# A change to a kernel

A Trainium2 kernel in raw Bass. Each change is traced through the code before it is run; then its result is given, and at the end why.

## The inputs

From the reference program:

~~~python
D_MODEL = 1024
BATCH = 1
SEQ = 1024
DEPTH = 2
CHUNK = 64
N_EVEN = (DEPTH + 1) // 2
N_ODD = DEPTH // 2
A_HEADS = 8
A_KV_HEADS = 2
A_HEAD_DIM = 64
A_WINDOW = 128
A_WIN_CHUNKS = A_WINDOW // CHUNK
ROPE_THETA = 10000.0
B_HEADS = 4
B_HEAD_DIM = 128
B_CONV = 4
NORM_EPS = 1e-6
C_WIDTH = D_MODEL
C_HEADS = 4
C_BLOCK = C_WIDTH // C_HEADS
C_CONV = 4
C_EXP = 8.0
N_GROUPS = 4
EXPERTS_PER_GROUP = 8
N_EXPERTS = N_GROUPS * EXPERTS_PER_GROUP
TOP_K_INNER = 2
D_EXPERT = 512
MOE_BLOCK = 128
DN_ALPHA = (2.0 * DEPTH) ** 0.25
DN_BETA = (8.0 * DEPTH) ** -0.25
LN_EPS = 1e-5
A_Q = A_HEADS * A_HEAD_DIM
A_KV = A_KV_HEADS * A_HEAD_DIM
B_W = B_HEADS * B_HEAD_DIM
HYB_IN = A_Q + 2 * A_KV + 4 * B_W + 2 * B_HEADS
HYB_MIX = A_Q + B_W
HYB_SPLITS = [A_Q, A_Q + A_KV, A_Q + 2 * A_KV, A_Q + 2 * A_KV + 3 * B_W,
              A_Q + 2 * A_KV + 4 * B_W, A_Q + 2 * A_KV + 4 * B_W + B_HEADS]
kernel_name = "hybrid_swa_deltanet_rglru_hmoe"
F32 = jnp.float32
~~~

The reference program's inputs, by name, type and shape:

~~~text
x: float32 [1, 1024, 1024]
positions: int32 [1, 1024]
hyb_w_in: float32 [1, 1024, 2824]
hyb_sinks: float32 [1, 8]
hyb_conv_w: float32 [1, 4, 1536]
hyb_a_log: float32 [1, 4]
hyb_dt_bias: float32 [1, 4]
hyb_norm_g: float32 [1, 128]
hyb_w_out: float32 [1, 1024, 1024]
rec_w_in: float32 [1, 1024, 2048]
rec_conv_w: float32 [1, 4, 1024]
rec_conv_b: float32 [1, 1024]
rec_w_a: float32 [1, 4, 256, 256]
rec_b_a: float32 [1, 1024]
rec_w_x: float32 [1, 4, 256, 256]
rec_b_x: float32 [1, 1024]
rec_lambda: float32 [1, 1024]
rec_w_out: float32 [1, 1024, 1024]
moe_rg_w: float32 [2, 1024, 4]
moe_rg_b: float32 [2, 4]
moe_re_w: float32 [2, 1024, 32]
moe_re_b: float32 [2, 32]
moe_w_gate: float32 [2, 32, 1024, 512]
moe_w_up: float32 [2, 32, 1024, 512]
moe_w_down: float32 [2, 32, 512, 1024]
ln_g: float32 [2, 2, 1024]
ln_b: float32 [2, 2, 1024]
~~~

## The kernel

This version passes the check below. Parts that the changes do not touch are left out, as marked.

~~~python
from contextlib import ExitStack
import numpy as np
import concourse.bass as bass
from concourse import mybir
from concourse.alu_op_type import AluOpType as ALU
ACT = mybir.ActivationFunctionType
F32 = mybir.dt.float32
F32R = mybir.dt.float32r
I32 = mybir.dt.int32
BF16 = mybir.dt.bfloat16
AX = mybir.AxisListType.X
P = 128
SEQ = 1024
# ... lines 14 to 19 left out
CONV = 4
# ... lines 21 to 24 left out
EXPERTS = GROUPS * PER_GROUP
ROUTES = GROUPS + EXPERTS
F = 512
FC = F // P
OVERFLOW = 18
TABLE = EXPERTS + OVERFLOW + 2
BLOCKS = EXPERTS + 2 * OVERFLOW + 2
STATIC, LIGHT = 4, 14
L = P // 2
NOBODY = 1 << 20
PIECE = 2048
RAW, EARLY, SPLIT = 6, 3, 4
# ... lines 37 to 42 left out
    return sum(kind in kinds for kind in KIND[:n])
C_ID, C_UTRI, C_USTRICT, C_ONES = 0, P, 2 * P, 3 * P
C_AMASK = 4 * P
C_IOTA = C_AMASK + P
C_INV = C_IOTA + P
# ... lines 48 to 54 stand in the diff
    c = np.zeros((P, N_CONST), np.float32)
    p = np.arange(P)
    i, j = p[:, None], p[None, :]
    c[:, C_ID:C_ID + P] = i == j
    c[:, C_UTRI:C_UTRI + P] = i <= j
# ... lines 60 to 65 left out
    c[:, C_INV] = np.where(p % A_HD < half, -1.0, 1.0) * inv[p % half]
    for t in range(2 * NT):
        c[:, C_TOKEN + 3 * t] = t * P
        c[:, C_TOKEN + 3 * t + 1] = p + 1
        c[:, C_TOKEN + 3 * t + 2] = t % NT * P
# ... lines 71 to 76 stand in the diff
        self.eng, self.sem, self.base, self.n = eng, sem, base, 0
    def link(self, ins):
        self.n += 1
        ins.then_inc(self.sem, 1)
        self.eng.wait_ge(self.sem, self.base + self.n)
def program(nc, a, out):
    ctx = ExitStack()
    with ctx:
        def sb(name, shape, dt=F32, scope=ctx):
            return scope.enter_context(nc.sbuf_tensor(name, shape, dt))
# ... lines 87 to 91 left out
        def sem(name):
            stage_sems.append(nc.alloc_semaphore(name))
            return stage_sems[-1]
# ... lines 95 to 100 left out
        ps = ctx.enter_context(nc.psum_tensor("ps", [P, 8, HALF], F32))
# ... lines 102 to 105 left out
        cst = sb("cst", [P, N_CONST])
# ... lines 107 to 111 left out
        m = Machine(nc, a, sb, sb_both, sem, ps, h, h_r, hT, hT_r, hT_b, cst, rows, gates, src_idx, dst_idx, ctl, h_dram, y_dram)
# ... lines 113 to 119 left out
        for layer in range(2):
# ... lines 121 to 128 left out
            with experts:
                raw = sb(f"raw{layer}", [P, EARLY, PIECE], scope=experts)
                landed = [sem(f"landed{layer}{slot}") for slot in range(RAW)]
                route = Route(m, layer, experts)
# ... lines 133 to 135 left out
class Machine:
    def __init__(self, nc, a, sb, sb_both, sem, ps, h, h_r, hT, hT_r, hT_b, cst, rows, gates, src_idx, dst_idx, ctl, h_dram, y_dram):
        self.nc, self.a, self.sb, self.sem = nc, a, sb, sem
        self.sb_both, self.h_r, self.hT_r, self.hT_b = sb_both, h_r, hT_r, hT_b
        self.ps, self.h, self.hT, self.cst, self.rows = ps, h, hT, cst, rows
        self.gates, self.src_idx, self.dst_idx, self.ctl = gates, src_idx, dst_idx, ctl
        self.h_dram, self.y_dram = h_dram, y_dram
    def c(self, at, n=P):
        return self.cst[:, at:at + n]
# ... lines 145 to 156 left out
    nc, a, sb, sem = m.nc, m.a, m.sb, m.sem
# ... lines 158 to 183 left out
def project(m, qT, kT, v_tok, z, bkq, bkq_r, vb, vb_r, beta, g_raw):
    nc, a, sb, sem, ps, hT = m.nc, m.a, m.sb, m.sem, m.ps, m.hT
    scope = ExitStack()
    with scope:
# ... lines 188 to 200 left out
        raw = sb("raw", [P, 2, CONV - 1 + SEQ], scope=scope)
# ... lines 202 to 222 left out
        with nc.Block() as block:
            @block.sync
            def _(sp):
# ... lines 226 to 235 left out
                sp.dma_start(m.cst[:], a["cst"]).then_inc(s_in, 16)
# ... lines 237 to 239 left out
                def turn_halves(n):
# ... lines 241 to 243 left out
                    for b in range(4):
                        to, of = SUB * b, SUB * (b ^ 1)
                        sp.dma_start(sq[to:to + SUB, n % 2, :], raw[of:of + SUB, n % 2, CONV - 1:]).then_inc(s_rot[n % 2], 16)
# ... lines 247 to 305 left out
            def _(act):
                steps = Steps(act, s_act)
                def take_w(n):
# ... lines 309 to 311 left out
                    act.activation(w_hi(n), w_ch[:, n % 2], ACT.Copy).then_inc(w_taken, 1)
                for t in range(NT):
                    if t % 2 == 0:
# ... lines 315 to 319 left out
                        for chunks, high in x_hi_parts:
                            act.activation(high[:, :, cols], hT[:, chunks, cols], ACT.Copy).then_inc(x_taken, 1)
# ... lines 322 to 325 left out
                    act.activation(small[:, t, :], ps[:, t % 4, P:P + 8], ACT.Copy).then_inc(evac, 1)
# ... lines 327 to 345 left out
                for n in range(N_CH):
# ... lines 347 to 351 left out
                    else:
# ... lines 353 to 356 left out
                        act.activation(raw[:, n % 2, CONV - 1:].rearrange("p (u f) -> p u f", u=2), out, ACT.Copy).then_inc(evac, 1)
# ... lines 358 to 375 left out
            def _(v):
                steps = Steps(v, s_dve)
                steps.link(v.memset(eps[:], NORM_EPS))
                v.memset(raw[:, :, 0:CONV - 1], 0.0).then_inc(zero, 1)
# ... lines 380 to 382 left out
                for q in range(4):
                    cols = slice(2 * q * P, 2 * (q + 1) * P)
                    v.wait_ge(proj, 2 * q + 2)
                    for k, (chunks, high) in enumerate(x_hi_parts):
                        v.wait_ge(x_taken, 2 * q + k + 1)
                        take_low(v, x_lo[:, chunks, cols], hT[:, chunks, cols], high[:, :, cols]).then_inc(x_split, 1)
# ... lines 389 to 428 left out
                def finish_tile(n):
                    kind, i = ORDER[n]
                    both = ps[:, 4 + 2 * (n % 2):6 + 2 * (n % 2), :]
                    if kind == "r":
                        v.wait_ge(s_rot[n % 2], 64 * (1 + sum(KIND[b] == "r" for b in range(n % 2, n, 2))))
                        dst = qT[:, i, :] if i < 4 else kT[:]
                        steps.link(v.tensor_tensor(dst, raw[:, n % 2, CONV - 1:], cos, ALU.mult))
                        steps.link(v.tensor_tensor(tmp, sq[:, n % 2, :], sin, ALU.mult))
                        v.tensor_tensor(dst, dst, tmp, ALU.add).then_inc(fin, 1)
                    else:
                        v.wait_ge(post, ahead(n, "qkv") + 1)
                        v.tensor_tensor(vb[:, :, i, :], both.rearrange("p u (t f) -> p (u t) f", f=P),
                                        beta[:, :, i:i + 1].to_broadcast([P, NT, P]), ALU.mult).then_inc(fin, 1)
# ... lines 442 to 444 left out
                def divide(n):
                    kind, i = ORDER[n]
                    kq = int(kind == "q")
                    dst = bkq[:, kq, i, :]
# ... lines 449 to 475 left out
        self.banks_read, self.queries_scaled, self.scratch = banks_read, queries_scaled, scratch
# ... lines 477 to 479 left out
def delta_keys(m, block, scope, v_tok, v_back, s_v, bkq, kbg, kg, attnT, beta, g_raw, Gc, glast, at_dram, bt_dram, s_sys, joins, inverse):
    nc, sb, sem, ps = m.nc, m.sb, m.sem, m.ps
    H, C = B_HEADS, P // 2
# ... lines 483 to 493 left out
    bank = lambda b: ps[:, b, :].rearrange("p (h w) -> p h w", w=P)
    col = lambda x: x[:, :, None].to_broadcast([P, H, P])
    span = lambda t: slice(t * P, (t + 1) * P)
    @block.tensor
    def _(pe):
        pe.matmul(ps[:, 0, 0:NT * H], m.c(C_UTRI), g_raw[:].rearrange("p t h -> p (t h)"),
                  start=True, stop=True).then_inc(summed, 1)
        pe.transpose(ps[0:NT * H, 7, 0:P], beta[:].rearrange("p t h -> p (t h)"), m.c(C_ID)).then_inc(b_turned, 1)
# ... lines 502 to 529 left out
    def _(act):
        act.wait_ge(b_turned, 1)
        act.activation(bT[:], ps[0:NT * H, 7, 0:P], ACT.Copy).then_inc(bt_out, 1)
        act.wait_ge(gc_out, 1)
        act.activation(bg[:], Gc[:], ACT.Exp).then_inc(bg_exp, 1)
        for t in range(NT):
# ... lines 536 to 547 left out
            act.activation(ends[:, j], g[:, :, P - 1], ACT.Copy).then_inc(gexp, 1)
# ... lines 549 to 566 left out
    def _(v):
# ... lines 568 to 572 left out
        def last_gap(t):
            v.wait_ge(gexp, t + 1)
            v.tensor_tensor(kgs[:, t % 2], ends[:, t % 2], Gc[:, t], ALU.subtract).then_inc(diff, 1)
        last_gap(0)
        v.wait_ge(bg_out, 1)
        for t in range(NT):
# ... lines 579 to 582 left out
            v.tensor_tensor(kg[:, t], bank(4 * j + 3), col(kgs[:, j]), ALU.mult).then_inc(keys_out, 1)
# ... lines 584 to 606 left out
def keys_and_attention(m, qT, kT, v_tok, bkq, kbg, kg, attnT, beta, g_raw, Gc, glast, at_dram, bt_dram, s_sys, joins, inverse):
    nc, sb, sem, ps, hT = m.nc, m.sb, m.sem, m.ps, m.hT
    scope = ExitStack()
    C = P // 2
    with scope:
# ... lines 612 to 617 left out
        s_dve, s_v, before = sem("att_dve"), sem("att_v_back"), sem("att_v_zero")
        sunk, shared, spread, share_out = (sem(f"att_{x}") for x in ("sunk", "shared", "spread", "share_out"))
        sink, below = m.rows[:, R_SINK:R_SINK + 8], mx[:, 0, 4, :]
        raw = lambda t: ps[:, 2 * (t % 2):2 * (t % 2) + 2, :].rearrange("p b (h w) -> p (b h) w", w=P)
        with nc.Block() as block:
# ... lines 623 to 743 left out
            def _(act):
                def exps(t):
# ... lines 746 to 749 left out
                    for hd in range(A_HEADS):
                        src = raw(t)[:, hd] if t else s[:, 0, hd]
# ... lines 752 to 756 left out
                def copy_p(t):
# ... lines 758 to 760 left out
                    act.activation(pT[:, t % 2].rearrange("p h w -> p (h w)"), ps[:, 4:6, :].rearrange("p b f -> p (b f)"),
                                   ACT.Copy).then_inc(p_out, 1)
                def copy_share(t):
# ... lines 764 to 768 left out
                    act.activation(share[:, t % 2, :], ps[:, 7, :], ACT.Copy).then_inc(share_out, 1)
# ... lines 770 to 776 left out
class Inverse:
    def __init__(self, m, scope, at_dram, bt_dram, t_dram, s_sys, s_inv):
        sb, sem = m.sb, m.sem
# ... lines 780 to 790 left out
    def load(self, sp):
        sp.wait_ge(self.written, 16 * NT * P // SUB)
        sp.dma_start(self.A[:], self.at_dram.rearrange("h t b j i -> (h t b) j i")).then_inc(self.loaded, 16)
# ... lines 794 to 831 left out
        self.both = space[:, :, 0:2].rearrange("p j n h w -> p j (n h) w")
# ... lines 833 to 846 left out
def delta_net(m, z, bkq, vb, kbg, kg, attnT, beta, glast, joins, w_out):
    nc, sb, sem, ps, hT = m.nc, m.sb, m.sem, m.ps, m.hT
    scope = ExitStack()
    H = B_HEADS
    PAIRS = NT // 2
    with scope:
# ... lines 853 to 867 left out
        bank = lambda b: ps[:, b, :].rearrange("p (h w) -> p h w", w=P)
        head = lambda b, hd: ps[:, b, hd * P:(hd + 1) * P]
        col = lambda x: x[:, :, None].to_broadcast([P, H, P])
# ... lines 871 to 883 left out
        with nc.Block() as block:
# ... lines 885 to 1052 left out
            def _(act):
                act.wait_ge(zeroed, 1)
                act.wait_ge(s_norm, 16)
                def copy_uw(t):
# ... lines 1057 to 1061 left out
                    act.activation(u[:, j], bank(TB(t)), ACT.Copy).then_inc(uw_out, 1)
# ... lines 1063 to 1072 left out
                def copy_y(t):
                    act.wait_ge(y_turned, t + 1)
                    act.activation(hT[:, 4:8, span(t)], bank(YB), ACT.Copy, scale=norm_g[:, 0:1]).then_inc(y_done, 1)
# ... lines 1076 to 1083 left out
def recurrent(m, gate, gate_r, w_first):
    nc, a, sb, sem, ps, hT = m.nc, m.a, m.sb, m.sem, m.ps, m.hT
    scope = ExitStack()
    with scope:
# ... lines 1088 to 1100 left out
        raw = gate[:, 5:KC, :].rearrange("p c s -> p (c s)")[:, 0:2 * (CONV - 1 + SEQ)].rearrange("p (j s) -> p j s", j=2)
# ... lines 1102 to 1109 left out
        N = 2 * KC
        ROWS = {1: (0,), 2: (1,), 3: (2, 3), 4: (4,), 5: (5, 6), 6: (7,)}
        with nc.Block() as block:
# ... lines 1113 to 1166 left out
            def _(act):
                def take_w(n):
                    if n >= 2:
                        act.wait_ge(s_w[n % 2], 16 * (n // 2))
                    act.activation(w_hi[:, n % 2], w_ch[:, n % 2], ACT.Copy).then_inc(w_taken, 1)
                def take_branch(hd):
# ... lines 1173 to 1180 left out
                    for kt in range(2):
                        act.activation(branch[hd][kt], xr[:, 2 * hd + kt, :], ACT.Copy).then_inc(ax_taken, 1)
# ... lines 1183 to 1185 left out
                    act.activation(ax_hi[:, hd % 2], w_ax[:, :, hd], ACT.Copy).then_inc(ax_taken, 1)
                take_w(0)
                for c in range(KC):
                    act.activation(x_hi[:, c, :], hT[:, c, :], ACT.Copy).then_inc(x_taken, 1)
# ... lines 1190 to 1193 left out
                for n in range(KC):
# ... lines 1195 to 1197 left out
                    act.activation(raw[:, n % 2, CONV - 1:].rearrange("p (u f) -> p u f", u=2),
                                   ps[:, 2 * (n % 2):2 * (n % 2) + 2, :], ACT.Copy).then_inc(evac, 1)
# ... lines 1200 to 1227 left out
            def _(v):
                steps = Steps(v, s_dve)
                v.memset(raw[:, :, 0:CONV - 1], 0.0).then_inc(zero, 1)
# ... lines 1231 to 1257 left out
                for n in range(KC):
                    v.wait_ge(evac, n + 1)
                    dst = xr[:, n, :]
# ... lines 1261 to 1313 left out
class LayerNorm:
# ... lines 1315 to 1341 left out
    def shift(self, pool, t):
# ... lines 1343 to 1346 left out
        sb = lambda x, shape: m.sb(f"{x}_rt{layer}", shape, scope=scope)
# ... lines 1348 to 1351 left out
        self.rank = sb("rank", [P, 2, NT])
        self.one = sb("one", [P, 2, NT, EXPERTS])
        self.seen = sb("seen", [P, EXPERTS])
def mix_and_route(m, layer, raw, landed, y, route, half_there):
    nc, a, sb, sem, ps, h, hT, cst = m.nc, m.a, m.sb, m.sem, m.ps, m.h, m.hT, m.cst
    scope = ExitStack()
    n_ = lambda x: f"{x}_o{layer}"
    with scope:
# ... lines 1360 to 1373 left out
        both = sb(n_("both"), [P, NT, EXPERTS], BF16, scope=scope)
# ... lines 1375 to 1389 left out
        masked, counted = sem(n_("masked")), sem(n_("counted"))
        chosen, ranked, placed, tabled, s_dve = (sem(n_(x)) for x in ("chosen", "ranked", "placed", "tabled", "dve"))
        order = [("y", 0), ("y", 1), ("w", 0), ("w", 1), ("y", 2), ("w", 2), ("w", 3), ("y", 3),
                 ("w", 4), ("w", 5), ("y", 4), ("w", 6), ("w", 7), ("y", 5), ("y", 6), ("y", 7)]
        if half_there:
            order = [("y", 0)] + [("w", n) for n in range(KC)] + [("y", t) for t in range(1, NT)]
# ... lines 1396 to 1403 left out
        BATCHES = [slice(0, 4), slice(4, 7), slice(7, 8)]
        LG, RK = slice(0, 4 * ROUTES), slice(4 * ROUTES, 4 * (ROUTES + EXPERTS))
        where = lambda k, part, n: ps[:, 6 + k % 2, part].rearrange("p (t r) -> p t r", t=4)[:, 0:n, :]
# ... lines 1407 to 1410 left out
        with nc.Block() as block:
# ... lines 1412 to 1418 left out
            def _(sp):
                for n in range(there, KC):
                    sp.dma_start(w_out[:, n, :], a["w_out"][layer][:, n, :]).then_inc(s_w[n], 16)
                residual = a["x"] if layer == 0 else m.h_dram
                for t in range(NT):
                    sp.dma_start(h[:, t, :], residual[span(t), :]).then_inc(s_h[t], 16)
                    if t == 0:
                        sp.dma_start(ln[:], a["ln"][layer, 0].partition_broadcast(P)).then_inc(s_ln, 16)
                        sp.dma_start(ln_col[:], a["ln_col"][layer]).then_inc(s_ln, 16)
                        sp.dma_start(w_route[:], a["w_route"][layer]).then_inc(s_wr, 16)
# ... lines 1429 to 1435 left out
            def _(pe):
# ... lines 1437 to 1481 left out
                def rank(k):
                    pe.wait_ge(chosen, k + 1)
                    if k:
                        pe.wait_ge(counted, k)
                    else:
                        pe.wait_ge(masked, 1)
                    first = BATCHES[k].start
                    for t in range(first, BATCHES[k].stop):
                        out = where(k, RK, 4)[:, t - first, :]
                        ones = ([seen_before[:, k - 1, :]] if k else []) + [both[:, b, :] for b in range(first, t)]
                        mm = pe.matmul(out, strict, both[:, t, :], start=True, stop=not ones)
                        for n, x in enumerate(ones):
                            mm = pe.matmul(out, all_ones, x, start=False, stop=(n == len(ones) - 1))
                    mm.then_inc(ranked, 1)
# ... lines 1496 to 1548 left out
            def _(v):
# ... lines 1550 to 1552 left out
                v.tensor_tensor(fold[:], m.c(C_ID, ROUTES), m.c(C_ID + C, ROUTES), ALU.add).then_inc(folds, 1)
                v.tensor_copy(masks[:], cst[:, C_USTRICT:C_USTRICT + 2 * P].rearrange("p (k w) -> p k w", k=2)).then_inc(masked, 1)
# ... lines 1555 to 1588 left out
                def shift(t):
# ... lines 1590 to 1599 left out
                def choose_one(t, g, e, f, sc):
# ... lines 1601 to 1615 left out
                    v.tensor_tensor(both[:, t, :], route.one[:, 0, t, :], route.one[:, 1, t, :], ALU.add).then_inc(chosen, 1)
                def choose(k):
# ... lines 1618 to 1623 left out
                    v.tensor_tensor(lg, where(k, LG, n), bias[:, None, :].to_broadcast([P, n, ROUTES]), ALU.add).then_inc(read, 1)
# ... lines 1625 to 1645 left out
                    v.tensor_tensor(both[:, at, :], route.one[:, 0, at, :], route.one[:, 1, at, :], ALU.add).then_inc(chosen, 1)
                def count(k):
                    at, seen = BATCHES[k], route.seen[:]
# ... lines 1649 to 1652 left out
                    elif k:
                        v.tensor_tensor(seen_before[:, 1, :], seen, seen_before[:, 0, :], ALU.add).then_inc(counted, 1)
                    else:
                        v.tensor_copy(seen_before[:, 0, :], seen).then_inc(counted, 1)
# ... lines 1657 to 1701 left out
            def _(act):
                for kind, n in order:
                    if kind == "y":
                        act.activation(y_hi[:, :, span(n)], y_in[:, :, span(n)], ACT.Copy).then_inc(y_taken, 1)
                    else:
                        if n >= there:
                            act.wait_ge(s_w[n], 16)
                        act.activation(w_hi[:, n, :], w_out[:, n, :], ACT.Copy).then_inc(w_taken, 1)
                for t in range(NT):
# ... lines 1711 to 1722 left out
                                             scale=ln_col[:, 0, c:c + 1], bias=ln_col[:, 1, c:c + 1])
                        if t == LAST:
                            ins.then_inc(low_out, 1)
                    if t < LAST:
                        ins.then_inc(low_out, 1)
# ... lines 1728 to 1738 stand in the diff
    def __init__(self, m, layer, route, scope, scratch):
        sb = lambda x, shape: m.sb(f"{x}_ov{layer}", shape, scope=scope)
        sem = lambda x: m.sem(f"{x}_ov{layer}")
        self.m, self.route = m, route
        spare = m.hT[:, 5, :]
        cut = lambda at, n: spare[:, at:at + n]
        self.NB = NB = TABLE - EXPERTS
        self.cand = cut(0, 2 * NT * EXPERTS).rearrange("p (x e) -> p x e", e=EXPERTS)
# ... lines 1747 to 1769 stand in the diff
                               start=(x == k == 0), stop=(x == 2 * NT - 1 and k == 1))
        if part:
            mm.then_inc(self.tabled, 1)
    def exps(self, act):
# ... lines 1774 to 1802 stand in the diff
        for of_expert, n in ((self.ov[:, 2:3, :], 0), (self.load[:, 2:3, :], 5)):
            link(v.tensor_tensor(self.cand, one, of_expert.to_broadcast([P, NK, EXPERTS]), ALU.mult))
            link(v.tensor_reduce(self.k[:, n, :], self.cand, AX, ALU.add))
    def places(self, v):
        link = self.steps.link
        first, hi, bl, used, rank, ranks = (self.k[:, n, :] for n in range(6))
# ... lines 1809 to 1818 left out
    def assign(self, v):
        m, link = self.m, self.steps.link
        NK, NB = 2 * NT, self.NB
        bl, rank = self.k[:, 2, :], self.k[:, 4, :]
        iota = lambda n: m.cst[:, None, C_IOTA:C_IOTA + n].to_broadcast([P, NK, n])
        wide = lambda x, n: x[:, :, None].to_broadcast([P, NK, n])
        v.tensor_tensor(self.slot, iota(P), wide(rank, P), ALU.is_equal)
        at_block = self.cand[:, :, 0:NB]
        link(v.tensor_tensor(at_block, iota(NB), wide(bl, NB), ALU.is_equal))
        for k in range(2):
            token = m.cst[:, C_TOKEN + k:C_TOKEN + 3 * NK:3, None].to_broadcast([P, NK, NB])
# ... lines 1830 to 1854 stand in the diff
        v.wait_ge(self.tabled, 1)
        val, none, row = m.ps[:, 5, 0:NB], self.tab[:, 0, :], self.tab[:, 1, :]
        link(v.tensor_scalar(none, val, 0.0, float(NOBODY), ALU.is_equal, ALU.mult))
        link(v.scalar_tensor_tensor(row, val, -1.0, none, ALU.add, ALU.add))
        link(v.tensor_scalar(none, val, float(SEQ), -float(SEQ), ALU.is_gt, ALU.mult))
# ... lines 1860 to 1864 left out
        link, gates, vd = self.steps.link, self.m.gates, self.vd
# ... lines 1866 to 1871 left out
def expert_blocks(m, layer, raw, landed, route, out, w_next):
    nc, a, sb, sem, ps, cst, hT = m.nc, m.a, m.sb, m.sem, m.ps, m.cst, m.hT
    scope = ExitStack()
    n_ = lambda x: f"{x}_e{layer}"
    with scope:
# ... lines 1877 to 1890 left out
        gu = sb(n_("gate_up"), [P, 2, F], scope=scope)
        fold = sb(n_("fold64"), [P, L], scope=scope)
        over = Overflow(m, layer, route, scope, gu[:].rearrange("p k f -> p (k f)"))
# ... lines 1894 to 1896 left out
        act_g, hid = hT[:, 4, 0:F], hT[:, 4, F:2 * F]
        ring = ([raw[:, slot, :] for slot in range(EARLY)] + [more[:, slot, :] for slot in range(RAW - EARLY - 1)]
                + [hT[:, 6:8, :].rearrange("p a b -> p (a b)")])
        taken, split, used = sem(n_("taken")), sem(n_("split")), sem(n_("used"))
        x_turned, x_high, x_split, silu, hid_out, h_turned, h_high, h_split, y_out, y_free = (sem(n_(q)) for q in
            ("x_turned", "x_high", "x_split", "silu", "hid_out", "h_turned", "h_high", "h_split", "y_out", "y_free"))
        idx_src, idx_dst, go = sem(n_("idx_src")), sem(n_("idx_dst")), sem(n_("dma_may_go"))
        gate_out, up_out, y_high, folds = (sem(n_(q)) for q in ("gate_out", "up_out", "y_high", "folds"))
        gathered = [sem(n_(f"gathered{j}")) for j in range(2)]
        scattered = [sem(n_(f"scattered{j}")) for j in range(2)]
        def every_block(eng, body, between=None):
# ... lines 1908 to 1911 left out
            eng.wait_ge(over.listed, 1)
            eng.wait_ge(over.ready, 1)
# ... lines 1914 to 1921 left out
        start = lambda q: isinstance(q, int) and q == 0
        first = lambda q, j: start(q) and j == 0
        light = lambda q, j: j == 1 and not (isinstance(q, int) and 2 * q < STATIC)
        light_before = lambda q, j: j == 0 and not (isinstance(q, int) and 2 * q <= STATIC)
# ... lines 1926 to 1933 stand in the diff
                at = k if first(q, j) else 6 * j - 2 + k
                self.q, self.at = q, at
                self.raw, self.split = at % RAW, at % SPLIT
                self.early = start(q)
            def number(self, back=0):
                return 12 * self.q + self.at - back
            def before(self, back):
                return not self.early or self.at >= back
            def landings(self):
                return 16 * (12 // RAW * self.q + self.at // RAW + 1)
        with nc.Block() as block:
            @block.sync
            def _(sp):
                def expert(b):
# ... lines 1948 to 1966 stand in the diff
                    if not first(q, j):
                        e = expert(b - 1)
                        for k in range(4, 6):
                            load(e, k, Piece(q, j, k))
                sp.wait_ge(gathered[0], 16)
# ... lines 1972 to 1978 stand in the diff
                last_token, last_row = pool.to_reg(SEQ - 1), pool.to_reg(2 * SEQ - 1)
                def column(b):
                    if isinstance(b, int) and b < STATIC:
                        return b
                    return pool.value_load(m.ctl[0:1, bass.ds(BLOCKS + b, 1)], min_val=0, max_val=TABLE - 1)
# ... lines 1984 to 2004 left out
                def body(q, j):
                    b = 2 * q + j
                    if isinstance(q, int) and b + 2 == STATIC:
                        pool.wait_ge(over.listed, 1)
# ... lines 2009 to 2023 left out
            def _(pe):
# ... lines 2025 to 2039 left out
                def out_of_hidden(p, c0, both):
                    pe.wait_ge(split, p.number() + 1)
                    for c in range(c0, c0 + 2):
                        for half in range(2):
# ... lines 2044 to 2046 left out
                            if both:
                                mm = two(pe, ps[:, 6 + half, :], hid_hi[:, c, :], w, c == 0, c == FC - 1)
                            else:
                                mm = three(pe, ps[:, 6 + half, :], (hid_hi[:, c, :], hid_lo[:, c, :]), w, c == 0, c == FC - 1)
                    mm.then_inc(used, 1)
# ... lines 2052 to 2058 stand in the diff
                    for k in range(2):
                        for c in range(FC):
                            mm = pe.matmul(ps[:, 4, k * F // 2 + c * L:k * F // 2 + (c + 1) * L], gu[:, k, c * P:(c + 1) * P], fold[:],
                                           start=True, stop=True)
                    mm.then_inc(h_turned, 1)
                def body(q, j):
# ... lines 2065 to 2068 left out
                    if light_before(q, j):
                        pe.wait_ge(gate_out, q - 2)
# ... lines 2071 to 2087 left out
                    if not first(q, j):
# ... lines 2089 to 2091 left out
                        for k in range(2):
                            out_of_hidden(Piece(q, j, 4 + k), 2 * k, False)
                def between(b):
                    if b == 0:
# ... lines 2096 to 2103 stand in the diff
                pe.wait_ge(h_split, 2 * r + 2)
                pe.wait_ge(y_out, 2 * r + 1)
                for k in range(2):
                    out_of_hidden(Piece(r, 2, k), 2 * k, True)
                pe.wait_ge(x_split, 2 * r + 3)
                mix_and_turn(pe)
            @block.scalar
            def _(act):
                def take(p):
                    act.wait_ge(landed[p.raw], p.landings())
                    if p.before(SPLIT):
                        act.wait_ge(used, p.number(SPLIT - 1))
                    act.activation(w_hi[:, p.split, :], ring[p.raw], ACT.Copy).then_inc(taken, 1)
                def take_x(b, j, both):
                    act.wait_ge(x_turned, b + 1)
                    if both:
                        act.activation(x_hi[:, j, :, hi_cols], by_chunk(0, 2)[:, :, hi_cols], ACT.Copy).then_inc(x_high, 1)
                    else:
                        act.activation(x_hi[:, j].rearrange("p c w -> p (c w)"), ps[:, 0:2, :].rearrange("p b f -> p (b f)"),
                                       ACT.Copy).then_inc(x_high, 1)
                def take_hidden(b):
                    act.wait_ge(h_turned, b + 1)
                    act.activation(hid_hi[:].rearrange("p c w -> p (c w)"), ps[:, 4, :], ACT.Copy).then_inc(h_high, 1)
                def take_folded(b):
                    act.wait_ge(hid_out, b + 1)
                    act.activation(hid_hi[:, :, hi_cols], halved(hid[:, 0:F // 2]), ACT.Copy).then_inc(h_high, 1)
                def copy_y(b, j, done, both):
                    act.wait_ge(used, done)
                    act.wait_ge(y_free, b + 1)
                    out = ps[:, 6:8, :].rearrange("p b f -> p (b f)")
                    if both:
                        act.activation(y[0:L, j, :], out[0:L], ACT.Copy).then_inc(y_high, 1)
                    else:
# ... lines 2137 to 2147 stand in the diff
                def activate_folded(b):
                    act.wait_ge(h_turned, b + 1)
                    act.activation(act_g[:, 0:F // 2], ps[:, 4, 0:F // 2], ACT.Silu).then_inc(silu, 1)
                def body(q, j):
                    b = 2 * q + j
# ... lines 2153 to 2163 left out
                    else:
# ... lines 2165 to 2174 left out
                        else:
                            take(Piece(q, j, 4))
                            act.wait_ge(hid_out, b)
# ... lines 2178 to 2198 left out
            def _(v):
                def rest(p):
                    v.wait_ge(taken, p.number() + 1)
                    v.tensor_tensor(w_lo[:, p.split, :], ring[p.raw], w_hi[:, p.split, :].bitcast(F32), ALU.subtract
                                    ).then_inc(split, 1)
                def rest_x(b, j, both):
                    v.wait_ge(x_high, b + 1)
                    if both:
                        v.tensor_tensor(x_hi[:, j, :, lo_cols], by_chunk(0, 2)[:, :, hi_cols], x_hi[:, j, :, hi_cols].bitcast(F32),
                                        ALU.subtract).then_inc(x_split, 1)
                    else:
                        v.tensor_tensor(x_lo[:, j].rearrange("p c w -> p (c w)"), ps[:, 0:2, :].rearrange("p b f -> p (b f)"),
                                        x_hi[:, j].bitcast(F32).rearrange("p c w -> p (c w)"), ALU.subtract).then_inc(x_split, 1)
                def multiply(b, done, after_light):
                    v.wait_ge(silu, b + 1)
# ... lines 2214 to 2220 stand in the diff
                def rest_hidden(b):
                    v.wait_ge(h_high, b + 1)
                    v.tensor_tensor(hid_lo[:].rearrange("p c w -> p (c w)"), ps[:, 4, :],
                                    hid_hi[:].bitcast(F32).rearrange("p c w -> p (c w)"), ALU.subtract).then_inc(h_split, 1)
                def rest_folded(b):
# ... lines 2226 to 2232 left out
                def body(q, j):
                    b = 2 * q + j
                    if light_before(q, j):
                        for k in range(3):
                            rest(Piece(q, j, k))
                        multiply_folded(b - 1)
                        rest(Piece(q, j, 3))
                        rest_folded(b - 1)
                        rest(Piece(q, j, 4))
                        rest(Piece(q, j, 5))
# ... lines 2243 to 2251 stand in the diff
                        rest(Piece(q, j, 5))
                    else:
                        if not first(q, j):
                            rest(Piece(q, j, 0))
                            multiply(b - 1, 4 if start(q) else 12 * q + 6 * j - 4, False)
# ... lines 2257 to 2267 left out
                def between(b):
                    if b == 0:
                        over.listing(v)
                    if b == 1:
                        over.finish(v)
# ... lines 2273 to 2280 stand in the diff
                r = every_block(v, body, between)
                rest(Piece(r, 2, 0))
                rest(Piece(r, 2, 1))
                multiply_folded(2 * r + 1)
# ... lines 2285 to 2287 left out
def combine(m, layer, out, w_next, scope, y, ln, diag, rows_there):
    nc, a, sb, sem, ps, h, hT = m.nc, m.a, m.sb, m.sem, m.ps, m.h, m.hT
# ... lines 2290 to 2310 left out
    def transfer(sp):
        sp.wait_ge(rows_there, 1)
        rows = m.y_dram.rearrange("(k t p) d -> t k p d", k=2, p=P)
        for t in range(NT):
            for k in range(2):
                sp.dma_start(y[:, t, k, :], rows[t, k]).then_inc(s_y[t][k], 16)
            if t == 1 and last:
                sp.dma_start(ln[:, 0, :], a["ln"][layer, 1, 0].partition_broadcast(P)).then_inc(s_ln, 16)
            if t == 2 and last:
                sp.dma_start(ln[:, 1, :], a["ln"][layer, 1, 1].partition_broadcast(P)).then_inc(s_shift, 16)
# ... lines 2321 to 2364 left out
        steps = Steps(v, s_dve)
        link = steps.link
# ... lines 2367 to 2487 left out
~~~

## The check

Each version is built for the chip and then run in the instruction-level simulator with its race detector on. The run must end, and the outputs must be finite and agree with the reference within bounds. A version can fail by a data race, a semaphore race, a deadlock, NaN or inf, wrong values, a read of memory that it has not written, or a refusal by the build. The simulator fills memory that was never written with NaN and refuses most reads of bytes that still belong to an earlier tile.

## Change 1, to the kernel above

~~~diff
--- before.py
+++ after.py
@@ -48,7 +48,8 @@
 C_TOKEN = C_INV + 1
 C_COLUMN = C_TOKEN + 3 * 2 * NT
 C_DOWN = C_COLUMN + BLOCKS - EXPERTS
-N_CONST = C_DOWN + EXPERTS
+C_KEY = C_DOWN + EXPERTS
+N_CONST = C_KEY + 2
 R_SINK, R_ALOG, R_DT, R_ROUTE = 0, 8, 12, 16
 N_ROW = R_ROUTE + 2 * ROUTES
 def constants():
@@ -71,6 +72,8 @@
     c[:, C_COLUMN:C_DOWN:2] = EXPERTS + np.arange((BLOCKS - EXPERTS) // 2)
     c[:, C_COLUMN + 1:C_DOWN:2] = EXPERTS + OVERFLOW
     c[:, C_DOWN:C_DOWN + EXPERTS] = 100 - np.arange(EXPERTS)
+    c[:, C_KEY] = np.where(p < STATIC, NOBODY, p + 1)
+    c[:, C_KEY + 1] = np.where((p >= STATIC) & (p < EXPERTS), p, 0)
     return c
 class Steps:
     def __init__(self, eng, sem, base=0):
@@ -1728,11 +1731,14 @@
                     if t < LAST:
                         act.wait_ge(routed, t + 1)
                         act.activation(by_route[:, t % 2, :], halves, ACT.Copy).then_inc(routed_out, 1)
-def load_piece(sp, m, layer, e, k, dst, landed):
+def load_piece(sp, m, layer, e, k, dst, landed, chunks_apart=False):
     name = ("moe_w_gate", "moe_w_up", "moe_w_down")[k // 2]
     w = m.a[name][layer, bass.ds(e, 1)]
     chunks = KC if k < 4 else FC
-    src, steps = w.rearrange("e (p c) f -> p (e c) f", c=chunks), chunks // 2
+    if chunks_apart:
+        src, steps = w.rearrange("e (c p) f -> p (e c) f", c=chunks), chunks // 2
+    else:
+        src, steps = w.rearrange("e (p c) f -> p (e c) f", c=chunks), chunks // 2
     at = (k % 2) * steps
     sp.dma_start(dst.rearrange("p (c f) -> p c f", c=steps), src[:, at:at + steps, :]).then_inc(landed, 16)
 class Overflow:
@@ -1747,23 +1753,37 @@
         self.blk = m.hT_b[:, 5, 2 * 512:2 * 512 + 2 * 2 * NT * NB].rearrange("p (x k e) -> p x k e", k=2, e=NB)
         self.ov = cut(836, 4 * EXPERTS).rearrange("p (k e) -> p k e", e=EXPERTS)
         self.tab = cut(964, 3 * NB).rearrange("p (k e) -> p k e", e=NB)
-        self.pairs = scratch[:, 0:(EXPERTS - STATIC) ** 2].rearrange("p (i j) -> p i j", j=EXPERTS - STATIC)
-        self.cnt = scratch[0:1, 0:NB * EXPERTS].rearrange("p (n e) -> p n e", e=EXPERTS)
         self.slot = m.hT_b[:, 2, :].rearrange("p (b w) -> p b w", w=P)
         self.k = sb("k", [P, 6, 2 * NT])
         self.load = sb("load", [P, 3, EXPERTS])
-        self.order = sb("order", [1, EXPERTS - STATIC])
         self.g4 = sb("g4", [P, NT, GROUPS])
         self.vd = sb("vd", [P, 2, NT])
         self.ids = sb("ids", [1, 2 * BLOCKS + 1])
         self.counted, self.assigned, self.tabled, self.ready = sem("counted"), sem("assigned"), sem("tabled"), sem("ready")
         self.listed = sem("listed")
+        self.compared, self.ordered, self.offset, self.passed = sem("compared"), sem("ordered"), sem("offset"), sem("passed")
+        self.less = sb("less", [EXPERTS, EXPERTS])
+        self.perm = sb("perm", [EXPERTS, EXPERTS - STATIC])
+        self.col = sb("col", [EXPERTS, 3])
         self.s_exp, self.exp_out, self.s_dve = sem("exp_in"), sem("exp_out"), sem("dve")
     def count(self, pe):
         pe.matmul(self.m.ps[:, 5, 0:EXPERTS], self.m.c(C_ONES), self.route.seen[:], start=True, stop=True
+                  )
+        pe.matmul(self.m.ps[0:EXPERTS, 5, 2 * EXPERTS:2 * EXPERTS + 1], self.route.seen[:], self.m.c(C_ONES, 1), start=True, stop=True
                   ).then_inc(self.counted, 1)
+    def rank(self, pe):
+        pe.wait_ge(self.compared, 1)
+        ps, c, N = self.m.ps, self.m.cst, EXPERTS - STATIC
+        pe.matmul(ps[:, 5, EXPERTS:2 * EXPERTS], c[0:EXPERTS, C_ONES:C_ONES + P], self.less[:], start=True, stop=True)
+        pe.matmul(ps[0:1, 5, 3 * EXPERTS:3 * EXPERTS + N], c[0:EXPERTS, C_KEY + 1:C_KEY + 2], self.perm[:], start=True, stop=True
+                  ).then_inc(self.ordered, 1)
+    def owners(self, pe):
+        pe.wait_ge(self.offset, 1)
+        pe.matmul(self.m.ps[0:1, 5, 4 * EXPERTS:4 * EXPERTS + OVERFLOW + 1], self.col[:, 2:3],
+                  self.m.cst[0:EXPERTS, C_ID:C_ID + OVERFLOW + 1], start=True, stop=True).then_inc(self.passed, 1)
     def table(self, pe, part):
         pe.wait_ge(self.assigned, 1)
+        pe.wait_ge(self.listed, 1)
         for x in range(part * NT, (part + 1) * NT):
             for k in range(2):
                 mm = pe.matmul(self.m.ps[:, 5, 0:self.NB], self.slot[:, x, :], self.blk[:, x, k, :],
@@ -1774,29 +1794,38 @@
         act.wait_ge(self.s_exp, 2)
         act.activation(self.g4[:], self.g4[:], ACT.Exp)
         act.activation(self.vd[:, 0, :], self.vd[:, 0, :], ACT.Exp).then_inc(self.exp_out, 1)
-    def offsets(self, v):
+    def compare(self, v):
         self.steps = steps = Steps(v, self.s_dve)
         m, rt, ov, link = self.m, self.route, self.ov, steps.link
         v.tensor_tensor(self.g4[:], rt.lg[:, :, 0:GROUPS], rt.gmax[:, :, None].to_broadcast([P, NT, GROUPS]), ALU.subtract
                         ).then_inc(self.s_exp, 1)
         v.tensor_tensor(self.vd[:, 0, :], rt.top[:, 1, :], rt.top[:, 0, :], ALU.subtract).then_inc(self.s_exp, 1)
+        v.memset(ov[:, 3, :], 1.0)
+        v.memset(self.load[:, 2, :], 0.0)
+        v.wait_ge(self.counted, 1)
+        key, N = self.load[:, 0, :], EXPERTS - STATIC
+        v.scalar_tensor_tensor(key, m.ps[:, 5, 0:EXPERTS], float(EXPERTS), m.c(C_IOTA, EXPERTS), ALU.mult, ALU.add)
+        link(v.scalar_tensor_tensor(self.col[:, 0:1], m.ps[0:EXPERTS, 5, 2 * EXPERTS:2 * EXPERTS + 1], float(EXPERTS),
+                                    m.cst[0:EXPERTS, C_KEY:C_KEY + 1], ALU.mult, ALU.add))
+        link(v.tensor_scalar(self.less[:], key[0:EXPERTS], self.col[:, 0:1], None, ALU.is_ge))
+        link(v.tensor_reduce(self.col[:, 1:2], self.less[:, STATIC:], AX, ALU.add))
+        v.tensor_scalar(self.perm[:], m.cst[0:EXPERTS, C_IOTA:C_IOTA + N], self.col[:, 1:2], float(N - 1), ALU.add, ALU.is_equal
+                        ).then_inc(self.compared, 1)
+    def offsets(self, v):
+        m, ov, link = self.m, self.ov, self.steps.link
         magic, down = float(1.5 * 2 ** 23), 127.0 / 256.0
-        v.memset(ov[:, 3, :], 1.0)
-        v.wait_ge(self.counted, 1)
-        key, rank, shift = (self.load[:, n, :] for n in range(3))
-        movable, N = slice(STATIC, EXPERTS), EXPERTS - STATIC
-        v.memset(shift, 0.0)
-        link(v.scalar_tensor_tensor(key, m.ps[:, 5, 0:EXPERTS], float(EXPERTS), m.c(C_IOTA, EXPERTS), ALU.mult, ALU.add))
-        link(v.tensor_tensor(self.pairs, key[:, None, movable].to_broadcast([P, N, N]), key[:, movable, None].to_broadcast([P, N, N]),
-                             ALU.is_lt))
-        link(v.tensor_reduce(rank[:, 0:N], self.pairs, AX, ALU.add))
-        link(v.tensor_scalar(shift[:, movable], rank[:, 0:N], float(LIGHT), float(L), ALU.is_lt, ALU.mult))
+        shift = self.load[:, 2, :]
+        v.wait_ge(self.ordered, 1)
+        link(v.tensor_scalar(shift[:, STATIC:], m.ps[:, 5, EXPERTS + STATIC:2 * EXPERTS], float(LIGHT), float(L), ALU.is_lt, ALU.mult))
         link(v.tensor_tensor(ov[:, 0, :], m.ps[:, 5, 0:EXPERTS], shift, ALU.add))
         link(v.tensor_scalar(ov[:, 0, :], ov[:, 0, :], 1.0 / P, -1.0 / P - down, ALU.mult, ALU.add))
         link(v.tensor_scalar(ov[:, 0, :], ov[:, 0, :], magic, None, ALU.add))
         link(v.tensor_scalar(ov[:, 0, :], ov[:, 0, :], magic, 0.0, ALU.subtract, ALU.max))
         link(v.tensor_tensor_scan(ov[:, 1, :], ov[:, 3, :], ov[:, 0, :], 0.0, ALU.mult, ALU.add))
-        link(v.tensor_tensor(ov[:, 2, :], ov[:, 1, :], ov[:, 0, :], ALU.subtract))
+        v.tensor_tensor(ov[:, 2, :], ov[:, 1, :], ov[:, 0, :], ALU.subtract)
+        link(v.tensor_scalar(self.less[:], ov[0:EXPERTS, 1, :], m.cst[0:EXPERTS, C_TOKEN + 1:C_TOKEN + 2], None, ALU.is_lt))
+        v.tensor_reduce(self.col[:, 2:3], self.less[:], AX, ALU.add).then_inc(self.offset, 1)
+        v.wait_ge(self.offset, 1)
     def firsts(self, v):
         NK, link = 2 * NT, self.steps.link
         one = self.route.one[:].rearrange("p x t e -> p (x t) e")
@@ -1830,25 +1859,20 @@
             ins = v.tensor_tensor(self.blk[:, :, k, :], at_block, token, ALU.mult)
         ins.then_inc(self.assigned, 1)
     def listing(self, v):
-        m, link, NB, ids, cnt = self.m, self.steps.link, self.NB, self.ids, self.cnt
-        cst, inc, order = m.cst, self.ov[0:1, 1, :], self.order
-        N = EXPERTS - STATIC
-        rank, pairs = self.load[0:1, 1, 0:N], self.pairs[0:1]
-        col = slice(BLOCKS, 2 * BLOCKS)
-        link(v.memset(ids[:], 0.0))
-        link(v.tensor_tensor(pairs, rank[:, None, :].to_broadcast([1, N, N]),
-                             cst[0:1, C_IOTA:C_IOTA + N, None].to_broadcast([1, N, N]), ALU.is_equal))
-        link(v.tensor_tensor(pairs, pairs, cst[0:1, None, C_IOTA + STATIC:C_IOTA + EXPERTS].to_broadcast([1, N, N]), ALU.mult))
-        link(v.tensor_reduce(order[:], pairs, AX, ALU.add))
+        m, link, ids = self.m, self.steps.link, self.ids
+        cst, inc, N = m.cst, self.ov[0:1, 1, :], EXPERTS - STATIC
+        order = m.ps[0:1, 5, 3 * EXPERTS:3 * EXPERTS + N]
+        v.wait_ge(self.ordered, 1)
+        v.wait_ge(self.passed, 1)
+        v.memset(ids[:, EXPERTS:BLOCKS], 0.0)
+        link(v.tensor_copy(ids[:, 0:STATIC], cst[0:1, C_IOTA:C_IOTA + STATIC]))
         v.tensor_copy(ids[:, STATIC:EXPERTS:2], order[:, LIGHT:])
-        link(v.tensor_copy(ids[:, STATIC + 1:EXPERTS:2], order[:, 0:LIGHT]))
-        v.tensor_copy(ids[:, BLOCKS:BLOCKS + EXPERTS], ids[:, 0:EXPERTS])
+        v.tensor_copy(ids[:, STATIC + 1:EXPERTS:2], order[:, 0:LIGHT])
         v.tensor_copy(ids[:, BLOCKS + EXPERTS:2 * BLOCKS], cst[0:1, C_COLUMN:C_DOWN])
-        link(v.tensor_tensor(cnt, inc[:, None, :].to_broadcast([1, NB, EXPERTS]),
-                             cst[0:1, C_IOTA:C_IOTA + NB, None].to_broadcast([1, NB, EXPERTS]), ALU.is_le))
-        link(v.tensor_reduce(ids[:, EXPERTS:EXPERTS + 2 * (OVERFLOW + 1):2], cnt[:, 0:OVERFLOW + 1, :], AX, ALU.add))
-        link(v.tensor_scalar(ids[:, EXPERTS:BLOCKS], ids[:, EXPERTS:BLOCKS], float(EXPERTS - 1), None, ALU.min))
-        link(v.tensor_scalar(ids[:, 2 * BLOCKS:], inc[:, EXPERTS - 1:EXPERTS], float(EXPERTS // 2 - 3), None, ALU.add))
+        v.tensor_scalar(ids[:, 2 * BLOCKS:], inc[:, EXPERTS - 1:EXPERTS], float(EXPERTS // 2 - 3), None, ALU.add)
+        link(v.tensor_scalar(ids[:, EXPERTS:EXPERTS + 2 * (OVERFLOW + 1):2], m.ps[0:1, 5, 4 * EXPERTS:4 * EXPERTS + OVERFLOW + 1],
+                             float(EXPERTS - 1), None, ALU.min))
+        link(v.tensor_copy(ids[:, BLOCKS:BLOCKS + EXPERTS], ids[:, 0:EXPERTS]))
         v.tensor_copy(m.ctl[:], ids[:]).then_inc(self.listed, 1)
     def finish(self, v):
         m, link, NB = self.m, self.steps.link, self.NB
@@ -1926,8 +1950,6 @@
         light_two_before = lambda q, j: j == 1 and not (isinstance(q, int) and 2 * q <= STATIC)
         hi_cols, lo_cols = slice(0, L), slice(L, P)
         by_chunk = lambda bank, n: ps[:, bank:bank + n, :].rearrange("p b (c w) -> p (b c) w", w=P)
-        natural = lambda x: x.rearrange("p (w c) -> p w c", c=FC)
-        by_chunk_last = lambda x: x.rearrange("p (c w) -> p w c", c=FC)
         halved = lambda x: x.rearrange("p (c w) -> p c w", w=L)
         class Piece:
             def __init__(self, q, j, k):
@@ -1948,19 +1970,19 @@
                     if isinstance(b, int) and b < STATIC:
                         return b
                     return sp.value_load(m.ctl[0:1, bass.ds(b, 1)], min_val=0, max_val=EXPERTS - 1)
-                def load(e, k, p):
+                def load(e, k, p, of_light=False):
                     if p.early and p.at < EARLY:
                         return
                     if p.before(RAW):
                         sp.wait_ge(split, p.number(RAW - 1))
-                    load_piece(sp, m, layer, e, k, ring[p.raw], landed[p.raw])
+                    load_piece(sp, m, layer, e, k, ring[p.raw], landed[p.raw], of_light and k >= 4)
                 def body(q, j):
                     b = 2 * q + j
                     e = expert(b)
                     if light_before(q, j):
                         e_before = expert(b - 1)
                         for at, k in enumerate((0, 1, 4, 5, 2, 3)):
-                            load(e_before if k >= 4 else e, k, Piece(q, j, at))
+                            load(e_before if k >= 4 else e, k, Piece(q, j, at), True)
                         return
                     for k in range(4):
                         load(e, k, Piece(q, j, k))
@@ -1972,7 +1994,7 @@
                 r = every_block(sp, body)
                 e = expert(2 * r + 1)
                 for k in range(4, 6):
-                    load(e, k, Piece(r, 2, k - 4))
+                    load(e, k, Piece(r, 2, k - 4), True)
                 transfer(sp)
             @block.gpsimd
             def _(pool):
@@ -2052,7 +2074,7 @@
                 def turn_hidden(b):
                     pe.wait_ge(hid_out, b + 1)
                     for c in range(FC):
-                        mm = pe.transpose(ps[:, 4, c * P:(c + 1) * P], hid[:, c * P:(c + 1) * P], m.c(C_ID))
+                        mm = pe.transpose(ps[:, 4, c * P:(c + 1) * P], hid[:, c::FC], m.c(C_ID))
                     mm.then_inc(h_turned, 1)
                 def fold_and_turn(done):
                     pe.wait_ge(up_out, done)
@@ -2096,8 +2118,10 @@
                         over.table(pe, 0)
                         over.table(pe, 1)
                 over.count(pe)
+                over.rank(pe)
                 idle(m, pe, 7, 3)
                 turn_x(0, 1)
+                over.owners(pe)
                 pe.wait_ge(folds, 1)
                 r = every_block(pe, body, between)
                 fold_and_turn(r - 1)
@@ -2137,11 +2161,11 @@
                         act.activation(y[:, j, :], out, ACT.Copy).then_inc(y_out, 1)
                 def copy_gate(done):
                     act.wait_ge(used, done)
-                    act.activation(by_chunk_last(gu[:, 0, :]), natural(ps[:, 2, :]), ACT.Copy).then_inc(gate_out, 1)
+                    act.activation(gu[:, 0, :], ps[:, 2, :], ACT.Copy).then_inc(gate_out, 1)
                 def copy_up(done, n):
                     act.wait_ge(used, done)
                     act.wait_ge(gate_out, n)
-                    act.activation(by_chunk_last(gu[:, 1, :]), natural(ps[:, 3, :]), ACT.Copy).then_inc(up_out, 1)
+                    act.activation(gu[:, 1, :], ps[:, 3, :], ACT.Copy).then_inc(up_out, 1)
                 def activate(b, done):
                     act.wait_ge(used, done)
                     act.activation(act_g, ps[:, 2, :], ACT.Silu).then_inc(silu, 1)
@@ -2214,7 +2238,7 @@
                     v.wait_ge(used, done)
                     if after_light:
                         v.wait_ge(h_split, b)
-                    v.tensor_tensor(by_chunk_last(hid), natural(act_g), natural(ps[:, 3, :]), ALU.mult).then_inc(hid_out, 1)
+                    v.tensor_tensor(hid, act_g, ps[:, 3, :], ALU.mult).then_inc(hid_out, 1)
                 def multiply_folded(b):
                     v.wait_ge(silu, b + 1)
                     v.tensor_tensor(hid[:, 0:F // 2], act_g[:, 0:F // 2], ps[:, 4, F // 2:], ALU.mult).then_inc(hid_out, 1)
@@ -2243,9 +2267,9 @@
                     elif light_two_before(q, j):
                         for k in range(2):
                             rest(Piece(q, j, k))
+                        multiply(b - 1, 12 * q + 4, True)
                         add_y(j, q - 2)
                         rest(Piece(q, j, 2))
-                        multiply(b - 1, 12 * q + 4, True)
                         rest(Piece(q, j, 3))
                         rest(Piece(q, j, 4))
                         rest_hidden(b - 1)
@@ -2273,8 +2297,9 @@
                     if b == 2:
                         over.gate(v)
                 v.tensor_tensor(fold[:], m.c(C_ID, L), m.c(C_ID + L, L), ALU.add).then_inc(folds, 1)
+                over.compare(v)
+                rest(Piece(0, 0, 0))
                 over.offsets(v)
-                rest(Piece(0, 0, 0))
                 over.firsts(v)
                 rest(Piece(0, 0, 1))
                 rest_x(0, 0, False)
~~~

### Trace

1. Hunks in order.
- `constants`: two new columns, `C_KEY` (NOBODY for p < 4, else p+1) and `C_KEY + 1` (p for 4..31, else 0).
- `load_piece`: `chunks_apart` selects `(c p)` rows in place of `(p c)`.
- `Overflow.__init__`: `pairs`, `cnt`, `order` go; `less` [32,32], `perm` [32,28], `col` [32,3] and semaphores `compared`, `ordered`, `offset`, `passed` come.
- `count`, `rank`, `owners`: four more matmuls into PSUM bank 5; `table` also waits for `listed`.
- `compare`, `offsets`, `listing`: ranking moved to partitions, several `link` calls dropped.
- SP `load`: `of_light` for down pieces of light blocks.
- `turn_hidden`, `multiply`: the interleave moves from `multiply` to `hid[:, c::FC]`; `copy_gate`, `copy_up` drop theirs.
- PE start: `rank` and `owners` added. VectorE: `multiply` moves ahead of `add_y`; `compare`, `rest`, `offsets` reordered.

2. Bank 5 columns. Counts 0:32, ranks 32:64, count column 64, `order` 96:124 on partition 0, owners 128:147 on partition 0. The ranges are disjoint. Each matmul has `start=True, stop=True`. The Trainium skill, "PSUM — Partial Sum Buffer", states that such a matmul clears the written-bits of the bank and leaves the data. No group here accumulates, so earlier columns survive. Shapes: `seen` [128,32] as stationary with ones [128,1] gives [32,1]; ones [32,128] with `less` gives [128,32]; [32,1] with `perm` gives [1,28]; `col[:, 2:3]` with identity [32,19] gives [1,19]. All start at partition 0 and are fp32.

3. Bank 5 against engines. `counted` sits on the second matmul of `count`, and matmuls complete in program order, so both outputs stand when `compare` reads. `rank` waits for `compared`. Is the `key` read of `ps[:, 5, 0:EXPERTS]` done by then? It has no link of its own, but the next instruction is linked and three more follow before `.then_inc(self.compared, 1)`; the VectorE queue is in order. `offsets` reads after `v.wait_ge(self.ordered, 1)`; both PSUM reads are linked before `offset` rises, and `owners` waits for `offset`. `listing` reads after `ordered` and `passed`. `table` overwrites 0:20 after `assigned` and `listed`; the reads of `order` and of the owners precede two links and `listed`. The bank changes hands at a semaphore each time.

4. Ranks. With iota value j in column j (its line is left out; the `C_KEY` offset p+1 implies it), `less[p, j] = key[j] >= key[p] + 1` for movable p. For static p the threshold is at least 2^20, above 1024·32+31, so those rows are 0. The column sum is the number of movable experts with a smaller key, the old `rank`. The row sum over `less[:, STATIC:]` is 27 − rank, so `perm[p, n] = (n + 27 − rank == 27)` marks n = rank. Example: the smallest key has row sum 27 and marks n = 0; the largest has 0 and marks n = 27. Static rows mark n = 27 too, but their weight in `C_KEY + 1` is 0. `order[n]` equals the old value.

5. Owners. Old: entry n counts e with `inc[e] <= n`. New: `less[p, e] = inc[e] < p + 1`, `C_TOKEN + 1` holding p+1; the row sum lands in `col[:, 2]` and the identity matmul puts entries 0..18 in a row. Same numbers. `less` is rewritten here: its PE reader finished at `ordered`, and its VectorE readers are linked or behind `compared`.

6. Dropped links in `compare` and `offsets`. `memset(ov[:, 3, :])` and `memset(self.load[:, 2, :])` are followed by links before the scan and before `shift[:, STATIC:]` is written. `key` is followed by the linked `col[:, 0:1]` write, the pattern by which a later link covers an earlier unlinked write. `ov[:, 2, :]` is followed by a link and `v.wait_ge(self.offset, 1)` before `firsts` reads it. `load[:, 1]` is no longer read in the printed lines. No read directly follows its writer without a wait.

7. `listing` writes. `ids` has 2·70+1 entries. 0:4 from iota (formerly zeros), 4:32 even and odd from `order` (14 each), 32:70 memset then 19 even slots 32..68, 70:102 the copy, 102:140 the 38 constants, 140 the trip count. All are written before `m.ctl` is copied. The memset is closed by the first link before the `min` rewrites its even slots; the `min` link precedes the read of `ids[:, 0:EXPERTS]`. Entries 0:4 are bypassed by `b < STATIC: return b`.

8. Deadlock at the start? PE: `count`, `rank` (needs `compared`), `turn_x(0, 1)`, `owners` (needs `offset`). VectorE: `compare` needs `counted`; `rest(Piece(0,0,0))` needs `taken` 1, as before; `offsets` needs `ordered`. `turn_x(0, 1)` needs a gather; its lines are left out. If that gather waited on `listing`, which needs `passed`, a cycle would form, but `column(b)` returns static values for b < 4, the pool first waits for `listed` at `b + 2 == STATIC`, and `rest_x(0, 0, False)` stands before `listing` already. `table` at PE `between(0)` now needs `listed`, raised at VectorE `between(0)`. VectorE's `body(0, 0)` needs only PE work of `turn_x` and `body(0, 0)`, which precedes `table`. No printed cycle.

9. Heavy layout. Down pieces keep row f = 4p + c. `hid` is now natural, and `hid[:, c::FC]` transposes columns c, c+4, … so partition w holds f = 4w + c. This matches. The step is a plain element stride within the partition.

10. Light layout. `gu` natural, chunk c is `gu[:, k, c * P:(c + 1) * P]`, so f = 128c + p, matched by `(c p)`. Which loads are light? `light(q, j)` is j == 1 with 2q ≥ 4: blocks 5, 7, …. Their down pieces load in the `light_before` branch, `of_light and k >= 4`, first at q = 3, j = 0 for block 5, and in the tail for block 2r+1. The down pieces of blocks 0..4 and of even blocks load through the unchanged branch. The tail uses `fold_and_turn`, agreeing with `True`. Each run is 1024 contiguous elements, 2 per partition.

11. `multiply` ahead of `add_y`. In `light_two_before`, q = 3, j = 1: `multiply(6, 40, True)` waits `silu` 7, `used` 40, `h_split` 6. Pieces 36..41 are, at j = 0, gate 0, 1, down 4, 5 of block 5, up 2, 3, all split in the j = 0 body, and `rest_folded` raised `h_split` there. Could PE's up matmuls (`used` 41, 42 in that numbering) or `silu` depend on `add_y`? The value must be resolved: j = 1 has `at = 6 − 2 + k`, so j = 0 has `at = k − 2`, numbers 34..39, and `used` 40 is the last up piece. `add_y` and the PE and ACT bodies are left out. `add_y` combines banks 6:8 into `y`; `multiply` touches `hid`, `act_g`, bank 3. The buffers are disjoint, and PE next writes banks 6, 7 in `out_of_hidden` for block 6, after `h_split`, which `rest_hidden` raises behind `add_y` still. ACT's `activate` waits only for `used`; whether a wait on `y_out` precedes it cannot be read.

12. Space. `less`, `perm`, `col` add 128 + 112 + 12 bytes a partition and `order` frees 112; four semaphores per layer are added. No total can be formed from the printed lines.

13. Weighing. Values, layouts and counts agree in every printed line. The riskiest new accesses are the bank 5 handovers, closed by `pe.wait_ge(self.compared, 1)`, `pe.wait_ge(self.offset, 1)` and `pe.wait_ge(self.listed, 1)`. Remaining doubts are only possible faults: unlinked neighbours counted as a race, then a cycle through the unseen `add_y`. The forecast is a pass.

Verdict before the run: it passes the check (chance of passing: 66 in 100).

### Result

The version passed the check.

## Why change 1 passed

A near version failed with a data race:

~~~text
PsumBankConflict: PSUM bank conflict (core 0): DVE READ(ps) and the earlier PE WRITE(ps) both use PSUM bank 5, partitions 0-31, and nothing orders them: the earlier instruction is PE instruction #2698 and engine DVE is only synchronized with PE instructions through #2668.
Prior Instruction I-6158 :  PE Matmult out=[dt.float32@ps_set+2560:[[4096, 128], [1, 20]]] in=[dt.bfloat16@hT_b_set+11364:[[16384, 128], [1, 20]], dt.bfloat16@hT_b_set+4352:[[16384, 128], [1, 128]]] start_tensor_calc=False stop_tensor_calc=False tile_size=(128, 128) tile_position=(0, 0) 
[cut]
~~~

From that version to this one:

~~~diff
--- before.py
+++ after.py
@@ -1784,4 +1784,5 @@
     def table(self, pe, part):
         pe.wait_ge(self.assigned, 1)
+        pe.wait_ge(self.listed, 1)
         for x in range(part * NT, (part + 1) * NT):
             for k in range(2):
~~~

The most fragile place is PSUM bank 5. After the change `listing` reads it on VectorE: `order = m.ps[0:1, 5, 3 * EXPERTS:3 * EXPERTS + N]` (columns 96:124) and the owners (columns 128:147). `table` writes `self.m.ps[:, 5, 0:self.NB]`, columns 0:20, on all 128 partitions. The columns are disjoint, but the Trainium skill, "PSUM — Partial Sum Buffer", states that two engines on one bank and quadrant collide even at different addresses, so a semaphore must order them.

`pe.wait_ge(self.listed, 1)` does so: the three PSUM reads (two copies from `order`, then the linked `min` on the owners) stand ahead of two link waits and of the copy that raises `listed`. `assigned` rises at the end of `assign` and, by the near run, does not cover `listing`.

Without that line the run reported a DVE read of bank 5, partitions 0-31, unordered against I-6158, a bf16 matmul with 20 output columns, the shape of `table` (NB = 52 − 32). The message is cut before the reader; it runs after a `table` matmul, hence after `assigned`, and the wait on `listed` removes the fault, which among the printed lines leaves the three reads in `listing`. Before the change `listing` read only SBUF, so `table` needed no such wait.

The added wait closes no cycle in the run. The pass is the simulator's; a chip was not run.

The trace in hindsight. Step 3 decided it: it followed bank 5 from hand to hand and named `listed` as the guard of `table`.

Step 11 opened wrongly with "Pieces 36..41" and "`used` 41, 42"; it corrected itself to 34..39 and `used` 40, by the printed formula `6 * j - 2 + k`.

Steps 4 (iota values), 8 (gather, PE and VectorE bodies), 11 (`add_y`) and 12 (space) rested on left-out lines. The run settles those doubts, and the unlinked neighbours of step 6, for the simulator.

To carry over. When a change moves a VectorE read from SBUF into a PSUM bank that TensorE writes again later, check that each later matmul into that bank and quadrant waits on a semaphore raised after the read, even where the columns are disjoint.
